# A change to a kernel

A Trainium2 kernel in Tile for eight cores. Each change is traced through the code before it is run; then its result is given, and at the end why.

## The inputs

From the reference program:

~~~python
D_MODEL = 1024
BATCH = 1
SEQ = 512
DEPTH = 1
PLE_DIM = 256
M_HEADS = 4
M_HEAD_DIM = 128
M_WIDTH = M_HEADS * M_HEAD_DIM
M_CONV = 4
M_CHUNK = 64
DA_HEADS = 4
DA_HEAD_DIM = 64
DA_V_DIM = 2 * DA_HEAD_DIM
DA_QK_WIDTH = DA_HEADS * 2 * DA_HEAD_DIM
DA_WIDTH = DA_HEADS * DA_V_DIM
Q_BLOCK = 128
REL_BUCKETS = 32
REL_MAX_DIST = 128
D_FF = 2816
FFN_CONV = 3
N_BRANCHES = 2
EPS = 1e-6
NEG_BIG = -1e30
SPLITS = (M_WIDTH, M_WIDTH, M_WIDTH, M_WIDTH, M_HEADS, M_HEADS,
          DA_QK_WIDTH, DA_QK_WIDTH, DA_WIDTH, N_BRANCHES * D_MODEL)
IN_COLS = sum(SPLITS)
kernel_name = "hybrid_mlstm_diffattn_convffn_block"
_first_inputs = setup_float32
~~~

The reference program's inputs, by name, type and shape, before any split over the cores:

~~~text
x: bfloat16 [1, 512, 1024]
p: bfloat16 [1, 1, 512, 256]
rel_bias: bfloat16 [32, 4]
norm_mix_g: bfloat16 [1, 1024]
w_in: bfloat16 [1, 1024, 5640]
b_if: bfloat16 [1, 8]
m_conv_w: bfloat16 [1, 4, 1024]
m_conv_b: bfloat16 [1, 1024]
m_norm_g: bfloat16 [1, 512]
da_lambda: bfloat16 [1, 4, 64]
da_norm_g: bfloat16 [1, 512]
w_br_m: bfloat16 [1, 512, 1024]
w_br_d: bfloat16 [1, 512, 1024]
w_out: bfloat16 [1, 1024, 1024]
norm_ffn_g: bfloat16 [1, 1024]
w_up: bfloat16 [1, 1024, 5632]
ffn_conv_w: bfloat16 [1, 3, 5632]
ffn_conv_b: bfloat16 [1, 5632]
w_down: bfloat16 [1, 2816, 1024]
norm_ple_g: bfloat16 [1, 1024]
w_ple_gate: bfloat16 [1, 1024, 1024]
w_ple: bfloat16 [1, 256, 1024]
norm_final_g: bfloat16 [1024]
~~~

## The kernel

This version passes the check below. Parts that the changes do not touch are left out, as marked.

~~~python
import math
import numpy as np
import concourse.bass as bass
from concourse import mybir
from concourse.libnrt import ArmIdentity
from concourse.kernels.custom_comms import mesh
F32 = mybir.dt.float32
BF = mybir.dt.bfloat16
H = mybir.dt.float16
A = mybir.ActivationFunctionType
O = mybir.AluOpType
X = mybir.AxisListType.X
G8 = [list(range(8))]
EPS = 1e-6
YS = 0.125
AS = 0.0625
HS = 0.0625
def input_shard_spec():
    return {"p": (None, None, ("core_a", "core_b", "hbm"), None)}
def _buckets():
    n = np.arange(512)
    me = 16
    nf = np.maximum(n, 1).astype(np.float32)
    large = me + (np.log(nf / np.float32(me)) / np.float32(math.log(128 / me)) * np.float32(16)).astype(np.int32)
    large = np.minimum(large, 31)
    return np.where(n < me, n, large)
def kernel(tc, ins, outs):
    nc = tc.nc
    V, S, P, T, SY = nc.vector, nc.scalar, nc.gpsimd, nc.tensor, nc.sync
# ... lines 30 to 51 left out
    ohd = nc.inline_tensor(oh, name="ohd")
    bscr = nc.dram_tensor("bscr", [128 * 640], BF, kind="Internal")
    from contextlib import ExitStack
    ctx = ExitStack()
    with ctx:
        sb = ctx.enter_context(tc.sbuf_pool(name="sb", bufs=1))
        sm = ctx.enter_context(tc.sbuf_pool(name="sm", bufs=1))
        def tl(shape, dt, name, tag=None):
            return sb.tile(shape, dt, name=name, tag=tag or name)
        def ld(dst, src):
            SY.dma_start(out=dst, in_=src)
        wz = tl([128, 512], BF, "wz")
        V.memset(wz[:], 0.0)
        expo = tl([128, 4], F32, "expo")
# ... lines 66 to 74 left out
        xt = tl([128, 4, 1024], BF, "xt")
# ... lines 76 to 81 left out
        ohs = tl([33, 640], H, "ohs")
        rb = tl([33, 1], BF, "rb")
        V.memset(rb[32:33, :], -1e30)
        xo = tl([128, 512], BF, "xo")
        gffn = tl([128, 512], BF, "gffn")
# ... lines 87 to 98 left out
        recv1 = tl([128, 8, 192], H, "recv1")
        idb = tl([8, 8], BF, "idb")
        gmix = tl([128, 8], BF, "gmix")
        gmixB = tl([128, 8, 128], BF, "gmixB")
        id16, sel16, idA = k16[:, 0:128], k16[:, 128:192], k16[:, 192:320]
        id32, blk32, tri32 = k32[:, 0:128], k32[:, 128:256], k32[:, 256:384]
        msk32 = k32[:, 384:512]
        idbf = kbf[:]
        w8 = tl([128, 8, 8], BF, "w8")
        b8 = tl([128, 8], BF, "b8")
        cwr = tl([8, 128], BF, "cwr")
        cbr = tl([1, 2, 128], BF, "cbr")
        gm = tl([128, 128], BF, "gm")
        bv = tl([128, 640], BF, "bv", "x1")
        BT = tl([128, 512], BF, "BT", "x1g")
        lv = tl([128, 4, 64], BF, "lv")
        gd = tl([128, 128], BF, "gd")
        rbB = tl([33, 128], BF, "rbB")
        h4 = pid & 3
        off = h4 * 128 + ((pid >> 2) & 1) * 2056
        ET = mybir.EngineType
        tiny = tl([128, 1], F32, "tiny")
        S.activation(tiny[:], expo[:, 0:1], A.Ln, scale=-2.0)
        with tc.manual_schedule(engines={ET.SP}):
            ld(xt[:, 0, :], ins["x"][0, 0:128, :])
            ld(k16[:], c16d[:, :])
            ld(ohs[:], ohd[:, :])
            ld(rb[0:32, :], ins["rel_bias"][:, bass.ds(h4, 1)])
            for i in range(1, 4):
                ld(xt[:, i, :], ins["x"][0, i * 128:(i + 1) * 128, :])
            ld(gmix[:], ins["norm_mix_g"][0].rearrange("(k p) -> p k", p=128))
        def ldmix(j):
            ld(wmix[:, :, j * 128:(j + 1) * 128], w_in[:, :, bass.ds(off + j * 512, 128)])
        def ldrest():
            for j in range(2):
                ld(wg[:, :, j * 128:(j + 1) * 128], w_in[:, :, bass.ds(pid * 128 + 3592 + j * 1024, 128)])
            for b, nm in enumerate(("w_br_m", "w_br_d")):
                for q in range(2):
                    ld(wbr[:, b * 4 + q * 2:b * 4 + q * 2 + 2, :], ins[nm][0].rearrange("(k p) c -> p k c", p=128)[:, q * 2:q * 2 + 2, :])
            for h in range(2):
                ld(xo[h * 64:(h + 1) * 64, :], ins["x"][0, bass.ds(pid * 64, 64), h * 512:(h + 1) * 512])
                ld(gffn[h * 64:(h + 1) * 64, :], ins["norm_ffn_g"][0:1, h * 512:(h + 1) * 512].broadcast_to([64, 512]))
            for b in range(4):
                ld(wo[:, b * 2:b * 2 + 2, :], ins["w_out"][0].rearrange("(k p) c -> p k c", p=128)[:, b * 2:b * 2 + 2, :])
        def dummies(pw, n):
            for _ in range(n):
                T.matmul(pw[:], wz[:, 0:128], wz[:], start=True, stop=True)
        def phase1(sp, ptile, pv, hook):
            xns, pts = [], []
            for i in range(4):
                xns.append(sp.tile([128, 1024], H, name=f"xn{i}"))
            def stat(i):
                st = sts[i]
                V.tensor_scalar(st[:, 1:2], st[:, 0:1], 1.0 / 1024, EPS, O.mult, O.add)
                P.tensor_tensor(st[:, 2:3], st[:, 1:2], expo[:, 0:1], O.pow)
            def xn(i):
                V.tensor_scalar(xns[i][:], xt[:, i, :], sts[i][:, 2:3], None, O.mult)
            def tr(i):
                pt = ptile()
                for k in range(8):
                    T.transpose(pt[:, k, :], xns[i][:, k * 128:(k + 1) * 128], id16)
                pts.append(pt)
            def ev(i):
                V.tensor_tensor(hT[:, :, i * 128:(i + 1) * 128], pts[i][:], gmixB[:], O.mult)
            stat(0)
            xn(0)
            tr(0)
            stat(1)
            xn(1)
            tr(1)
            stat(2)
            V.tensor_copy(gmixB[:], gmix[:].unsqueeze(2).broadcast_to([128, 8, 128]))
            V.tensor_copy(idb[:], id16[0:8, 0:8])
            hook(0)
            ev(0)
            vproj(pv, 0)
            stat(3)
            xn(2)
            tr(2)
            ev(1)
            vproj(pv, 1)
            xn(3)
            ev(2)
            tr(3)
            hook(1)
            vproj(pv, 2)
            ev(3)
            hook(2)
        def vproj(pv, tt):
            for k in range(8):
                T.matmul(pv[:, tt, :], hT[:, k, tt * 128:(tt + 1) * 128], wmix[:, k, 256:384], start=k == 0, stop=k == 7)
        def gmm(pgt, b, s4):
            s = b * 4 + s4
            for k in range(8):
                T.matmul(pgt[0:64, s4, :], hT[:, k, s * 64:(s + 1) * 64], wg[:, k, 0:128], start=k == 0, stop=k == 7)
                T.matmul(pgt[64:128, s4, :], hT[:, k, s * 64:(s + 1) * 64], wg[:, k, 128:256], start=k == 0, stop=k == 7)
        def gact(sp, pgt, b, E):
            tg = sp.tile([128, 4, 128], F32, name="tg", bufs=2)
            S.activation(tg[:], pgt[:], A.Tanh, scale=0.5)
            E.tensor_scalar(send1[:, b * 4:b * 4 + 4, 64:192], tg[:], 1.0, 0.5, O.add, O.mult)
        def mlstm():
            with tc.tile_pool(name="psm", bufs=1, space=bass.MemoryType.PSUM) as ps, tc.sbuf_pool(name="spm", bufs=1) as sp:
                wif = sp.tile([128, 8, 2], BF, name="wif")
                bif32 = sp.tile([128, 2], F32, name="bif32")
                cw = sp.tile([128, 8], F32, name="cw")
                dg = sp.tile([128, 8, 128], H, name="dg")
                pq_ = lambda name, shape, dt=F32: ps.tile(shape, dt, name=name, tag="pq", bufs=2)
                small = lambda name, shape, dt=F32: ps.tile(shape, dt, name=name, tag="small")
                pv = ps.tile([128, 4, 128], F32, name="pv", tag="gv")
                pre = [sp.tile([128, 515], H, name=f"pre{j}") for j in range(2)]
                v1 = sp.tile([128, 4, 129], H, name="v1")
                lfp = sp.tile([128, 4], F32, name="lfp")
                dt_ = sp.tile([128, 1], F32, name="dt_")
                for j in range(2):
                    V.memset(pre[j][:, 0:3], 0.0)
                V.memset(v1[:, :, 128:129], 1.0)
                V.memset(lfp[:, 0:1], 0.0)
                def pifm(tts):
                    for tt in tts:
                        for k in range(8):
                            T.matmul(pif[:, tt, :], hT[:, k, tt * 128:(tt + 1) * 128], wif[:, k, :], start=k == 0, stop=k == 7)
                def hook(n):
                    if n == 1:
                        pcw = small("pcw", [128, 8], BF)
                        T.transpose(pcw[:], cwr[:], idb[:])
                        S.copy(cw[:], pcw[:])
                        for j in range(8):
                            S.activation(dg[:, j, :], id16, A.Copy, scale=cw[:, j:j + 1])
                        for j in range(2):
                            V.tensor_copy(wif[:, :, j:j + 1], w8[:, :, bass.ds(h4 + 4 * j, 1)])
                            V.tensor_copy(bif32[:, j:j + 1], b8[:, bass.ds(h4 + 4 * j, 1)])
                phase1(sp, lambda: pq_("pt", [128, 8, 128], H), pv, hook)
                pif = small("pif", [128, 4, 2])
                pifm(range(4))
                z = sp.tile([128, 4], F32, name="z")
                V.tensor_scalar(z[:], pif[:, :, 1], bif32[:, 1:2], None, O.add)
                nz = sp.tile([128, 4], F32, name="nz")
                V.scalar_tensor_tensor(nz[:], z[:], -1.0, z[:], O.mult, O.min)
                az = sp.tile([128, 4], F32, name="az")
                P.tensor_tensor(az[:], ebase[:], nz[:], O.pow)
                S.activation(az[:], az[:], A.Ln, bias=1.0)
                iz = sp.tile([128, 4], F32, name="iz")
                V.tensor_scalar(iz[:], pif[:, :, 0], bif32[:, 0:1], None, O.add)
                S.activation(dt_[:], az[:, 0:1], A.Tanh)
                def proj(pq, j, ks):
                    for k in ks:
                        T.matmul(pq[:], wmix[:, k, j * 128:(j + 1) * 128], hT[:, k, :], start=k == 0, stop=k == 7)
                pq0 = pq_("pq0", [128, 512])
                proj(pq0, 0, range(8))
                S.copy(pre[0][:, 3:515], pq0[:])
                lf = sp.tile([128, 4], F32, name="lf")
                V.scalar_tensor_tensor(lf[:], z[:], 0.0, az[:], O.min, O.subtract)
                V.tensor_copy(lfp[:, 1:2], lf[:, 0:1])
                V.tensor_tensor(lfp[:, 2:3], lf[:, 0:1], lf[:, 1:2], O.add)
                V.tensor_tensor(lfp[:, 3:4], lfp[:, 2:3], lf[:, 2:3], O.add)
                vproj(pv, 3)
                S.copy(v1[:, :, 0:128], pv[:])
                pF = small("pF", [128, 4])
                T.matmul(pF[:], tri32, lf[:], start=True, stop=False)
                T.matmul(pF[:], ones32[:], lfp[:], start=False, stop=True)
                Fs = sp.tile([128, 4], F32, name="Fs")
                V.tensor_copy(Fs[:], pF[:])
                ng = sp.tile([128, 4], F32, name="ng")
                V.tensor_tensor(ng[:], Fs[:], iz[:], O.subtract)
                pq1 = pq_("pq1", [128, 512])
                proj(pq1, 1, range(3))
                pgr = small("pgr", [1, 512])
                for tt in range(4):
                    T.transpose(pgr[:, tt * 128:(tt + 1) * 128], ng[:, tt:tt + 1], id32)
                nMr = sp.tile([1, 512], F32, name="nMr")
                V.tensor_tensor_scan(nMr[:], pgr[:], zrow[:], 0.0, O.min, O.min)
                g = sp.tile([128, 4], F32, name="g")
                V.tensor_scalar(g[:], ng[:], -1.0, None, O.mult)
                proj(pq1, 1, range(3, 8))
                S.copy(pre[1][:, 3:515], pq1[:])
                def conv(j):
                    pc = pq_("pc", [128, 512])
                    T.matmul(pc[:], cbr[:, j, :], onerow[:], start=True, stop=False)
                    for t in range(4):
                        T.matmul(pc[:], dg[:, j * 4 + t, :], pre[j][:, t:t + 512], start=False, stop=t == 3)
                    return pc
                def silu(j, pc):
                    th = sp.tile([128, 512], F32, name="th", bufs=2)
                    S.activation(th[:], pc[:], A.Tanh, scale=0.5)
                    q2 = sp.tile([128, 512], H, name=f"q2{j}")
                    V.scalar_tensor_tensor(q2[:], th[:], 1.0, pc[:], O.add, O.mult)
                    return q2
                pc0 = conv(0)
                pM = ps.tile([128, 512], F32, name="pM", tag="pM")
                T.matmul(pM[:], ones32[0:1, :], nMr[:], start=True, stop=True)
                q2 = silu(0, pc0)
                pc1 = conv(1)
                pMt = small("pMt", [128, 4])
                for tt in range(4):
                    T.transpose(pMt[:, tt:tt + 1], nMr[:, tt * 128:(tt + 1) * 128], id32[0:1, 0:1])
                Ds = [sp.tile([128, 512 - 128 * st], H, name=f"D{st}") for st in range(4)]
                nMd = sp.tile([128, 4, 128], F32, name="nMd")
                V.tensor_tensor(nMd[:], pM[:].rearrange("p (a b) -> p a b", a=4), msk32.unsqueeze(1).broadcast_to([128, 4, 128]), O.add)
                def dexp(st):
                    if st < 3:
                        S.activation(Ds[st][:, 128:], pM[:, (st + 1) * 128:512], A.Exp, bias=g[:, st:st + 1])
                def dexpd(st):
                    S.activation(Ds[st][:, 0:128], nMd[:, st, :], A.Exp, bias=g[:, st:st + 1])
                dexp(0)
                dexpd(0)
                k2 = silu(1, pc1)
                pg0 = ps.tile([128, 4, 128], F32, name="pgt", tag="gv")
                gmm(pg0, 0, 0)
                gmm(pg0, 0, 1)
                dexp(1)
                dexpd(1)
                dexp(2)
                dexpd(2)
                dexpd(3)
                em = sp.tile([128, 4], F32, name="em")
                V.tensor_tensor(em[:], pMt[:], Fs[:], O.subtract)
                S.activation(em[:], em[:], A.Exp)
                Ps = []
                def score(st):
                    L = 512 - 128 * st
                    pS = pq_("pS", [128, 512])
                    T.matmul(pS[:, 0:L], k2[:, st * 128:(st + 1) * 128], q2[:, st * 128:512], start=True, stop=True)
                    Pt = sp.tile([128, L], H, name=f"P{st}")
                    V.scalar_tensor_tensor(Pt[:], pS[:, 0:L], 128 ** -0.5 / 4, Ds[st][:], O.mult, O.mult)
                    Ps.append(Pt)
                po = ps.tile([128, 4, 128], F32, name="po", tag="md")
                def oproj(tt):
                    for k in range(8):
                        T.matmul(po[:, tt, :], hT[:, k, tt * 128:(tt + 1) * 128], wmix[:, k, 384:512], start=k == 0, stop=k == 7)
                num = [ps.tile([128, 2, 256], F32, name=f"num{j}", tag=f"num{j}") for j in range(2)]
                rs = sp.tile([128, 4], F32, name="rs")
                dn = sp.tile([128, 4], F32, name="dn")
                ss = sp.tile([128, 4], F32, name="ss")
                cc = (1.0 / (0.5 * YS)) ** 2
                def nums(j):
                    for tt in (2 * j, 2 * j + 1):
                        for st in range(tt + 1):
                            T.matmul(num[j][:, tt - 2 * j, 0:129], Ps[st][:, (tt - st) * 128:(tt - st + 1) * 128], v1[:, st, :], start=st == 0, stop=st == tt)
                    for tt in (2 * j, 2 * j + 1):
                        jq = sp.tile([128, 128], F32, name="jq", bufs=2)
# ... lines 339 to 343 left out
                    V.scalar_tensor_tensor(ss[:, c], ss[:, c], cc / 128, dn[:, c], O.mult, O.add)
                    P.tensor_tensor(rs[:, c], ss[:, c], expo[:, c], O.pow)
                oproj(0)
                score(0)
# ... lines 348 to 355 left out
                tho = sp.tile([128, 4, 128], F32, name="tho")
                S.activation(tho[:], po[:], A.Tanh, scale=0.5)
                sgo = sp.tile([128, 4, 128], H, name="sgo")
                V.scalar_tensor_tensor(sgo[:], tho[:], 1.0, gm[:].unsqueeze(1).broadcast_to([128, 4, 128]), O.add, O.mult)
                gmm(pg0, 0, 2)
                gmm(pg0, 0, 3)
                gact(sp, pg0, 0, P)
                pg1 = ps.tile([128, 4, 128], F32, name="pgt1", tag="pM")
                for s4 in range(4):
                    gmm(pg1, 1, s4)
                py = small("py", [128, 512], H)
                for tt in range(4):
                    y = sp.tile([128, 128], H, name="y", bufs=4)
                    V.scalar_tensor_tensor(y[:], num[tt // 2][:, tt % 2, 0:128], rs[:, tt:tt + 1], sgo[:, tt, :], O.mult, O.mult)
                    T.transpose(py[:, tt * 128:(tt + 1) * 128], y[:], id16)
                V.tensor_copy(send1[:, :, 0:64], py[:].rearrange("p (s r) -> p s r", s=8))
                gact(sp, pg1, 1, V)
        def diffattn():
            with tc.tile_pool(name="psd", bufs=1, space=bass.MemoryType.PSUM) as ps, tc.sbuf_pool(name="spd", bufs=1) as sp:
                lam = sp.tile([128, 1], F32, name="lam")
                pv = ps.tile([128, 4, 128], F32, name="pv", tag="po", bufs=2)
                dl = sp.tile([128, 1], F32, name="dl")
                def hook(n):
                    if n == 1:
                        S.activation(dl[:], expo[:, 0:1], A.Exp)
                phase1(sp, lambda: ps.tile([128, 8, 128], H, name="pt", tag="s1", bufs=2), pv, hook)
                lp = sp.tile([128, 2, 64], F32, name="lp")
                lvv = lv[:].rearrange("p (a b) d -> p a b d", b=2)
                V.tensor_tensor(lp[:], lvv[:, :, 0, :], lvv[:, :, 1, :], O.mult)
                ls = sp.tile([128, 2], F32, name="ls")
                V.reduce_sum(ls[:], lp[:], X)
                S.activation(ls[:], ls[:], A.Exp)
                V.scalar_tensor_tensor(lam[:], ls[:, 1:2], 0.2, ls[:, 0:1], O.subtract, O.subtract)
                dv = sp.tile([128, 4, 128], H, name="dv")
                qT = sp.tile([128, 512], H, name="qT")
                kT = sp.tile([128, 512], H, name="kT")
                for j in range(2):
                    pq = ps.tile([128, 512], F32, name="pqd", tag="s1", bufs=2)
                    for k in range(8):
                        T.matmul(pq[:], wmix[:, k, j * 128:(j + 1) * 128], hT[:, k, :], start=k == 0, stop=k == 7)
                    if j == 0:
                        vproj(pv, 3)
                        S.copy(dv[:], pv[:])
                        V.tensor_scalar(qT[:], pq[:], 0.125, None, O.mult)
                    else:
                        S.copy(kT[:, 0:256], pq[:, 0:256])
                        V.tensor_copy(kT[:, 256:512], pq[:, 256:512])
                cc = (1.0 / (0.8 * YS)) ** 2
                def smm(tt):
                    L = 128 * (tt + 1)
                    p12 = []
                    for j in range(2):
                        pS = ps.tile([128, 512], F32, name=f"pS{j}", tag=f"s{j+1}", bufs=2)
                        T.matmul(pS[:, 0:L], id16, BT[:, 512 - L:512], start=True, stop=False)
                        p12.append(pS)
                    for j in range(2):
                        T.matmul(p12[j][:, 0:L], qT[j * 64:j * 64 + 64, tt * 128:(tt + 1) * 128], kT[j * 64:j * 64 + 64, 0:L], start=False, stop=True)
                    return p12
                def smax(tt, p12):
                    L = 128 * (tt + 1)
                    nm = sp.tile([128, 2], F32, name="nm", bufs=4)
                    l12 = sp.tile([128, 2], F32, name="l12", bufs=4)
                    es = []
                    for j in range(2):
                        V.tensor_reduce(nm[:, j:j + 1], p12[j][:, 0:L], X, O.max, negate=True)
                        e = sp.tile([128, 512], H, name=f"e{j}", bufs=4)
                        S.activation(e[:, 0:L], p12[j][:, 0:L], A.Exp, bias=nm[:, j:j + 1], accum_out=l12[:, j:j + 1])
                        es.append(e)
                    return es, l12
                def diag(l12):
                    r12 = sp.tile([128, 2], F32, name="r12", bufs=4)
                    V.reciprocal(r12[:], l12[:])
                    dd = sp.tile([128, 2, 128], H, name="dd", bufs=2)
                    V.tensor_scalar(dd[:, 0, :], id16, r12[:, 0:1], None, O.mult)
                    V.tensor_scalar(dd[:, 1, :], id16, r12[:, 1:2], lam[:], O.mult, O.mult)
                    return dd
                def probT(tt, es, dd):
                    pa = ps.tile([128, 512], F32, name="pa", tag="pa")
                    for st in range(tt + 1):
                        c = slice(st * 128, (st + 1) * 128)
                        for j in range(2):
                            T.matmul(pa[:, c], es[j][:, c], dd[:, j, :], start=j == 0, stop=j == 1)
                    return pa
                def evT(tt, pa):
                    L = 128 * (tt + 1)
                    aT = sp.tile([128, 512], H, name="aT", bufs=2)
                    V.tensor_copy(aT[:, 0:L], pa[:, 0:L])
                    return aT
                def av(tt, aT):
                    po = ps.tile([128, 128], F32, name="po", tag="po", bufs=2)
                    for st in range(tt + 1):
                        T.matmul(po[:], aT[:, st * 128:(st + 1) * 128], dv[:, st, :], start=st == 0, stop=st == tt)
                    return po
                def ssq(po):
                    jk = sp.tile([128, 128], F32, name="jk", bufs=2)
                    ss = sp.tile([128, 2], F32, name="ssd", bufs=4)
                    S.activation(jk[:], po[:], A.Square, accum_out=ss[:, 0:1])
                    return ss
                def srs(ss):
                    V.tensor_scalar(ss[:, 0:1], ss[:, 0:1], cc / 128, cc * EPS, O.mult, O.add)
                    P.tensor_tensor(ss[:, 1:2], ss[:, 0:1], expo[:, 0:1], O.pow)
                def fin_y(po, ss):
                    y = sp.tile([128, 128], H, name="yd", bufs=4)
                    V.scalar_tensor_tensor(y[:], po[:], ss[:, 1:2], gd[:], O.mult, O.mult)
                    return y
                p3 = smm(3)
                p2 = smm(2)
                e3, l3 = smax(3, p3)
                e2, l2 = smax(2, p2)
                pg0 = ps.tile([128, 4, 128], F32, name="pgt", tag="g")
                for s4 in range(3):
                    gmm(pg0, 0, s4)
                d3 = diag(l3)
                p1 = smm(1)
                pa3 = probT(3, e3, d3)
                gmm(pg0, 0, 3)
                e1, l1 = smax(1, p1)
                a3 = evT(3, pa3)
# ... lines 474 to 476 left out
                o3 = av(3, a3)
                gact(sp, pg0, 0, P)
                e0, l0 = smax(0, p0)
                ss3 = ssq(o3)
                a2 = evT(2, pa2)
                d1 = diag(l1)
                srs(ss3)
                pg1 = ps.tile([128, 4, 128], F32, name="pgt", tag="g")
                gmm(pg1, 1, 0)
                pa1 = probT(1, e1, d1)
                o2 = av(2, a2)
                gmm(pg1, 1, 1)
                ss2 = ssq(o2)
                a1 = evT(1, pa1)
# ... lines 491 to 494 left out
                o1 = av(1, a1)
                gmm(pg1, 1, 2)
                gmm(pg1, 1, 3)
                ss1 = ssq(o1)
                a0 = evT(0, pa0)
# ... lines 500 to 502 left out
                ss0 = ssq(o0)
                gact(sp, pg1, 1, P)
                srs(ss0)
                y1 = fin_y(o1, ss1)
                y0 = fin_y(o0, ss0)
                py = ps.tile([128, 512], H, name="pyy", tag="s1", bufs=2)
                for tt, y in ((3, y3), (2, y2), (1, y1), (0, y0)):
                    T.transpose(py[:, tt * 128:(tt + 1) * 128], y[:], id16)
                V.tensor_copy(send1[:, :, 0:64], py[:].rearrange("p (s r) -> p s r", s=8))
                dummies(ps.tile([128, 512], F32, name="pwe", tag="s2", bufs=2), 16)
        order = {ET.SP, ET.PE, ET.DVE, ET.Activation}
        sts = [sm.tile([128, 4], F32, name=f"sx{i}") for i in range(4)]
        junk = [tl([128, 1024], BF, "junk", "prod")] * 2
        with tc.tile_pool(name="ps0", bufs=1, space=bass.MemoryType.PSUM) as ps0:
            pw = ps0.tile([128, 512], F32, name="pw")
            pb = [ps0.tile([128, 512], F32, name=f"pb{j}") for j in range(2)]
            with tc.manual_schedule(engines=order):
                V.tensor_copy(rbB[:], rb[:].broadcast_to([33, 128]))
                dummies(pw, 5)
                T.matmul(pb[0][:], rbB[:], ohs[:, 0:512], start=True, stop=True)
                T.matmul(pb[1][:, 0:128], rbB[:], ohs[:, 512:640], start=True, stop=True)
                dummies(pw, 3)
                for i in range(4):
                    S.activation(junk[i % 2][:], xt[:, i, :], A.Square, accum_out=sts[i][:, 0:1])
                S.copy(bv[:, 0:512], pb[0][:])
                S.copy(bv[:, 512:640], pb[1][:, 0:128])
                ldmix(2)
                for jj in range(2):
                    ld(cwr[jj * 4:jj * 4 + 4, :], ins["m_conv_w"][0][:, bass.ds(h4 * 128 + 512 * jj, 128)])
                ld(w8[:], w_in[:, :, 2048:2056])
                ld(b8[:], ins["b_if"][0:1, :].broadcast_to([128, 8]))
                ldmix(0)
                for jj in range(2):
                    ld(cbr[:, jj, :], ins["m_conv_b"][0:1, bass.ds(h4 * 128 + 512 * jj, 128)])
                ld(bscr[:].rearrange("(p f) -> p f", p=128), bv[:])
                ldmix(1)
                ld(BT[:], bass.AP(bscr, 127, [[639, 128], [1, 512]]))
                ld(lv[:], ins["da_lambda"][0:1].broadcast_to([128, 4, 64]))
                ld(k32[:], c32d[:, :])
                ld(kbf[:], cbd[:, :])
                ldmix(3)
                ld(gd[:], ins["da_norm_g"][0:1, bass.ds(h4 * 128, 128)].broadcast_to([128, 128]))
                ld(gm[:], ins["m_norm_g"][0:1, bass.ds(h4 * 128, 128)].broadcast_to([128, 128]))
                ldrest()
        side = [ArmIdentity(k, n=128).logical % 8 >= 4 for k in range(128)]
        alike, span = [], {0}
        for x in range(1, 128):
            if x not in span and all(side[k] == side[k ^ x] for k in range(128)):
                alike.append(x)
                span |= {y ^ x for y in span}
        order1 = {ET.PE, ET.DVE, ET.Activation}
        for arm in tc.SwitchCoreId([ET.SP, ET.PE, ET.DVE, ET.Activation, ET.Pool], n=128, alike=alike):
            with tc.manual_schedule(engines=order1):
                if side[arm]:
                    diffattn()
                else:
                    mlstm()
        mesh.tile_mesh_alltoall_device(tc, recv1[:], send1[:], replica_groups=G8)
        ps2 = ctx.enter_context(tc.tile_pool(name="ps2", bufs=1, space=bass.MemoryType.PSUM))
        pw2 = ps2.tile([128, 512], F32, name="pw2")
        def warm(n, rhs):
            for _ in range(n):
                T.matmul(pw2[:], wz[:, 0:128], rhs, start=True, stop=True)
        V.tensor_copy(wu[0:1, 0:1, 0:1], recv1[0:1, 0:1, 0:1])
        V.tensor_copy(wpl[0:1, 0:1, 0:1], recv1[0:1, 0:1, 0:1])
        w_up = ins["w_up"][0].rearrange("(k p) c -> p k c", p=128)
        wdn = ins["w_down"][0]
        with tc.manual_schedule(engines={mybir.EngineType.SP}):
            for kq in range(2):
                for j in (1, 0):
                    ld(wu[:, kq * 4:kq * 4 + 4, j * 352:(j + 1) * 352], w_up[:, kq * 4:kq * 4 + 4, bass.ds(pid * 352 + 2816 * j, 352)])
            for j in range(2):
                ld(fcr[0:3, j * 352:(j + 1) * 352], ins["ffn_conv_w"][0][:, bass.ds(pid * 352 + 2816 * j, 352)])
                ld(fcr[3:4, j * 352:(j + 1) * 352], ins["ffn_conv_b"][0:1, bass.ds(pid * 352 + 2816 * j, 352)])
            ld(pr[:], ins["p"][0, 0])
            for h in range(2):
                ld(gple[h * 64:(h + 1) * 64, :], ins["norm_ple_g"][0:1, h * 512:(h + 1) * 512].broadcast_to([64, 512]))
                ld(gfin[h * 64:(h + 1) * 64, :], ins["norm_final_g"][h * 512:(h + 1) * 512].unsqueeze(0).broadcast_to([64, 512]))
            ld(wpl[:], ins["w_ple"][0].rearrange("(k p) c -> p k c", p=128))
            ld(wd[:, 0:2, :], wdn[bass.ds(pid * 352, 256), :].rearrange("(k p) c -> p k c", p=128))
            ld(wd[0:96, 2, :], wdn[bass.ds(pid * 352 + 256, 96), :])
        big = lambda name, w=512: ps2.tile([128, w], F32, name=name, tag="big", bufs=5)
        dgl = tl([128, 1], F32, "dgl")
        S.activation(dgl[:], recv1[:, 0, 0:1], A.Gelu_apprx_tanh)
        order3 = {ET.PE, ET.DVE, ET.Activation}
        prod = tl([128, 1024], H, "prod")
        mxT = tl([128, 8, 64], H, "mxT")
        pmx = [ps2.tile([128, 4, 64], F32, name=f"pmx{i}", tag=("tr", "small")[i]) for i in range(2)]
        x1 = tl([128, 512], F32, "x1")
        x1g = tl([128, 512], F32, "x1g")
        st1 = sm.tile([128, 4], F32, name="st1")
# ... lines 594 to 596 left out
        jk = sm.tile([128, 256], F32, name="jkr", bufs=2)
        hv = lambda t: [t[:, 0:256], t[:, 256:512]]
        def rstd(st, halves, shadow):
            pst = ps2.tile([128, 1], F32, name="pst", tag="small")
            for c in range(2):
                S.activation(jk[:], halves[c], A.Square, accum_out=st[:, c:c + 1])
                T.matmul(pst[:], blk32, st[:, c:c + 1], start=c == 0, stop=c == 1)
            shadow()
            V.tensor_scalar(st[:, 2:3], pst[:], 1.0 / 1024, EPS, O.mult, O.add)
            P.tensor_tensor(st[:, 3:4], st[:, 2:3], expo[:, 0:1], O.pow)
            return st[:, 3:4]
        with tc.manual_schedule(engines=order3):
            warm(6, wz[:])
            pab = [big("pab") for _ in range(2)]
            for hh in range(2):
                for k in range(4):
                    T.matmul(pab[hh][0:64, :], recv1[:, k, 0:64], wbr[:, k, hh * 512:(hh + 1) * 512], start=k == 0, stop=k == 3)
                    T.matmul(pab[hh][64:128, :], recv1[:, 4 + k, 0:64], wbr[:, 4 + k, hh * 512:(hh + 1) * 512], start=k == 0, stop=k == 3)
            for hh in range(2):
                for q in range(2):
                    V.tensor_tensor(prod[:, hh * 512 + q * 256:hh * 512 + q * 256 + 256].rearrange("p (a b) -> p a b", a=2),
                                    pab[hh][:, q * 256:q * 256 + 256].rearrange("p (a b) -> p a b", a=2),
                                    recv1[:, hh * 4 + q * 2:hh * 4 + q * 2 + 2, 64:192], O.mult)
                    for k in (hh * 4 + q * 2, hh * 4 + q * 2 + 1):
                        T.matmul(pmx[hh][:, k - 4 * hh, :], prod[:, k * 128:(k + 1) * 128], sel16, start=True, stop=True)
                S.copy(mxT[:, hh * 4:hh * 4 + 4, :], pmx[hh][:])
            pz = [big("pz", 256) for _ in range(2)]
            for kq in range(2):
# ... lines 625 to 629 left out
            for c in range(2):
                V.scalar_tensor_tensor(hv(x1)[c], pz[c][:], 1.0 / YS, hv(xo)[c], O.mult, O.add)
            r1 = rstd(st1, hv(x1), lambda: V.tensor_tensor(x1g[:], x1[:], gffn[:], O.mult))
            warm(3, prod[:, 0:512])
            ph2 = [ps2.tile([128, 256], H, name=f"ph2{c}", tag=("tr", "small")[c]) for c in range(2)]
            V.tensor_scalar(hv(h2)[0], hv(x1g)[0], r1, None, O.mult)
            S.activation(hv(h2)[1], hv(x1g)[1], A.Copy, scale=r1)
            for c in range(2):
                for j in range(2):
                    T.transpose(ph2[c][:, j * 128:(j + 1) * 128], h2[:, c * 256 + j * 128:c * 256 + (j + 1) * 128], id16)
            V.tensor_copy(send2[0][:], ph2[0][:])
            V.tensor_copy(send2[1][:], ph2[1][:])
        with tc.collective(replica_groups=G8, shared_outs=[recv2[0][:], recv2[1][:]], sems=2) as cc_:
            for c in range(2):
                cc_.remote_dma_broadcast_einops(recv2[c][:], send2[c][:], remote_sem=cc_.sems[c], repeat="R p f -> S p R f")
# ... lines 645 to 652 left out
        ir1 = sm.tile([128, 1], F32, name="ir1")
        x1h = tl([128, 512], H, "x1h", "prod")
        x1l = tl([128, 512], H, "x1l", "mxT")
        with tc.manual_schedule(engines=order3):
            pfc = ps2.tile([128, 6, 4], BF, name="pfc", tag="small")
            for i, (c0, cn) in enumerate(mt):
                T.transpose(pfc[0:cn, i, :], fcr[:, c0:c0 + cn], idb[0:4, 0:4])
            ppT = ps2.tile([128, 2, 64], BF, name="ppT", tag="tr")
# ... lines 661 to 687 left out
        def up(part, i, mid=None):
            cn = mt[i][1]
            c0 = part * 352 + mt[i][0]
            pu = big("pu")
            for kk in range(8):
                j, h = kk // 2, kk % 2
                T.matmul(pu[0:cn, :], wu[:, h * 4 + j, c0:c0 + cn], recv2[j // 2][:, :, (j % 2) * 128 + h * 64:(j % 2) * 128 + h * 64 + 64], start=kk == 0, stop=kk == 7)
            return pu
        def convdve(pu, mi, cn):
            yg = sm.tile([128, 512], F32, name="yg", bufs=3)
            S.activation(yg[0:cn, :], pu[0:cn, :], A.Identity, scale=fcw[0:cn, mi, 2:3], bias=fcw[0:cn, mi, 3:4])
            V.scalar_tensor_tensor(yg[0:cn, 1:512], pu[0:cn, 0:511], fcw[0:cn, mi, 1:2], yg[0:cn, 1:512], O.mult, O.add)
            V.scalar_tensor_tensor(yg[0:cn, 2:512], pu[0:cn, 0:510], fcw[0:cn, mi, 0:1], yg[0:cn, 2:512], O.mult, O.add)
            return yg
        send3 = [tl([128, 8, 256], H, f"send3{c}", "wmix" if c == 0 else "wg") for c in range(2)]
        recv3 = [tl([128, 8, 256], H, f"recv3{c}", "xt" if c == 0 else None) for c in range(2)]
        def down(pd, s, c, i):
            cn = mt[i][1]
            for h in range(2):
                o = h * 512 + c * 256
                T.matmul(pd[h * 64:(h + 1) * 64, :], act[0:cn, i, s * 64:(s + 1) * 64], wd[0:cn, i, o:o + 256], start=i == 0, stop=i == 2)
        def dstore(pd, s, c):
            if s % 2:
                V.tensor_copy(send3[c][:, s, :], pd[:])
            else:
                S.copy(send3[c][:, s, :], pd[:])
        vp = [sm.tile([128, 514], H, name=f"vp{j}") for j in range(2)]
        for j in range(2):
            V.memset(vp[j][:, 0:2], 0.0)
        with tc.manual_schedule(engines={ET.PE}):
            for i in range(2):
# ... lines 719 to 721 left out
                gel = sm.tile([128, 512], H, name="gel", bufs=2)
# ... lines 723 to 728 left out
            gel = sm.tile([128, 512], H, name="gel", bufs=2)
# ... lines 730 to 742 left out
            for q in range(2):
                pvc = ps2.tile([128, 256], F32, name=f"pvc{q}", tag=("tr", "small")[q])
# ... lines 745 to 769 left out
        st2 = sm.tile([128, 4], F32, name="st2")
        sc2 = sm.tile([128, 1], F32, name="sc2")
# ... lines 772 to 774 left out
        st3 = sm.tile([128, 4], F32, name="st3")
        fin = tl([128, 512], BF, "fin")
        with tc.manual_schedule(engines=order3):
# ... lines 778 to 781 left out
            phg = [ps2.tile([128, 256], H, name=f"phg{c}", tag=("tr", "pw2")[c]) for c in range(2)]
            pst = ps2.tile([128, 1], F32, name="pst2", tag="small")
            pz2 = [big("pz2", 256) for _ in range(2)]
            def plemm(c, j0):
                for jj in (j0, j0 + 1):
                    for kh in range(2):
                        for h in range(2):
                            o = h * 512 + c * 256
                            T.matmul(pz2[c][h * 64:(h + 1) * 64, :], hgT[:, jj * 128 + kh * 64:jj * 128 + kh * 64 + 64], wpg[:, kh * 4 + jj, o:o + 256], start=jj == 0 and kh == 0, stop=jj == 3 and kh == 1)
            def sum2(c):
                for r in range(8):
                    T.matmul(px2[c][:], idA, recv3[c][:, r, :], start=False, stop=r == 7)
                V.tensor_tensor(hv(hg)[c], px2[c][:], hv(gr)[c], O.mult)
                S.activation(jk[:], px2[c][:], A.Square, accum_out=st2[:, c:c + 1])
            def hgt(c):
                for j in range(2):
                    T.transpose(phg[c][:, j * 128:(j + 1) * 128], hg[:, (2 * c + j) * 128:(2 * c + j + 1) * 128], id16)
                V.tensor_copy(hv(hgT)[c], phg[c][:])
                V.tensor_tensor(hv(base)[c], px2[c][:], hv(pwh)[c], O.add)
            def psum2(c):
                T.matmul(pst[:], blk32, st2[:, c:c + 1], start=c == 0, stop=c == 1)
# ... lines 803 to 828 left out
~~~

## The check

Each version is built for the chip and then run in the instruction-level simulator with its race detector on. The run must end, and the outputs must be finite and agree with the reference within bounds. A version can fail by a data race, a semaphore race, a deadlock, NaN or inf, wrong values, a read of memory that it has not written, or a refusal by the build. The simulator fills memory that was never written with NaN and refuses most reads of bytes that still belong to an earlier tile. Tile gives a tile its slot at its first write; tiles of one tag take their slots in the order in which the code first writes them, while other ready work may be reordered; a deadlock over slots is found when the kernel is built. The race detector takes semaphore waits and drains, with what follows from them, as order. Queue order serves between TensorE's matmuls and transposes, except in the row-tile case below; on another engine it does not order a compute instruction's write after an earlier compute instruction's read, whatever the distance. It also counts as data races, when nothing orders them, two engines on one PSUM bank and 32-partition quadrant, reads included; two matmuls from different row tiles of one tiling mode into one bank and quadrant; and two Pool instructions in which different Q7 cores both read or both write the same 16 partitions, the cores being counted from each operand's start partition. A wait on an engine's compute instruction covers its earlier compute instructions. Most reads of SBUF or PSUM bytes last written under another tensor's name are refused, padding included.

## Change 1, to the kernel above

~~~diff
--- before.py
+++ after.py
@@ -114,6 +114,8 @@
         lv = tl([128, 4, 64], BF, "lv")
         gd = tl([128, 128], BF, "gd")
         rbB = tl([33, 128], BF, "rbB")
+        wif = tl([128, 8, 2], BF, "wif")
+        bif32 = tl([128, 2], F32, "bif32")
         h4 = pid & 3
         off = h4 * 128 + ((pid >> 2) & 1) * 2056
         ET = mybir.EngineType
@@ -122,11 +124,11 @@
         with tc.manual_schedule(engines={ET.SP}):
             ld(xt[:, 0, :], ins["x"][0, 0:128, :])
             ld(k16[:], c16d[:, :])
-            ld(ohs[:], ohd[:, :])
-            ld(rb[0:32, :], ins["rel_bias"][:, bass.ds(h4, 1)])
             for i in range(1, 4):
                 ld(xt[:, i, :], ins["x"][0, i * 128:(i + 1) * 128, :])
             ld(gmix[:], ins["norm_mix_g"][0].rearrange("(k p) -> p k", p=128))
+            ld(ohs[:], ohd[:, :])
+            ld(rb[0:32, :], ins["rel_bias"][:, bass.ds(h4, 1)])
         def ldmix(j):
             ld(wmix[:, :, j * 128:(j + 1) * 128], w_in[:, :, bass.ds(off + j * 512, 128)])
         def ldrest():
@@ -143,10 +145,16 @@
         def dummies(pw, n):
             for _ in range(n):
                 T.matmul(pw[:], wz[:, 0:128], wz[:], start=True, stop=True)
-        def phase1(sp, ptile, pv, hook):
-            xns, pts = [], []
+        def phase1(sp, ps0, pv):
+            pw = ps0.tile([128, 512], F32, name="pw")
+            pb = [ps0.tile([128, 512], F32, name=f"pb{j}") for j in range(2)]
+            sts, xns, pts = [], [], []
             for i in range(4):
+                sts.append(sp.tile([128, 4], F32, name=f"st{i}"))
                 xns.append(sp.tile([128, 1024], H, name=f"xn{i}"))
+            def sq(i):
+                junk = sp.tile([128, 1024], BF, name="junk")
+                S.activation(junk[:], xt[:, i, :], A.Square, accum_out=sts[i][:, 0:1])
             def stat(i):
                 st = sts[i]
                 V.tensor_scalar(st[:, 1:2], st[:, 0:1], 1.0 / 1024, EPS, O.mult, O.add)
@@ -154,12 +162,15 @@
             def xn(i):
                 V.tensor_scalar(xns[i][:], xt[:, i, :], sts[i][:, 2:3], None, O.mult)
             def tr(i):
-                pt = ptile()
+                pt = ps0.tile([128, 8, 128], H, name="pt", bufs=2)
                 for k in range(8):
                     T.transpose(pt[:, k, :], xns[i][:, k * 128:(k + 1) * 128], id16)
                 pts.append(pt)
             def ev(i):
                 V.tensor_tensor(hT[:, :, i * 128:(i + 1) * 128], pts[i][:], gmixB[:], O.mult)
+            for i in range(4):
+                sq(i)
+            dummies(pw, 9)
             stat(0)
             xn(0)
             tr(0)
@@ -169,7 +180,11 @@
             stat(2)
             V.tensor_copy(gmixB[:], gmix[:].unsqueeze(2).broadcast_to([128, 8, 128]))
             V.tensor_copy(idb[:], id16[0:8, 0:8])
-            hook(0)
+            V.tensor_copy(rbB[:], rb[:].broadcast_to([33, 128]))
+            T.matmul(pb[0][:], rbB[:], ohs[:, 0:512], start=True, stop=True)
+            T.matmul(pb[1][:, 0:128], rbB[:], ohs[:, 512:640], start=True, stop=True)
+            S.copy(bv[:, 0:512], pb[0][:])
+            S.copy(bv[:, 512:640], pb[1][:, 0:128])
             ev(0)
             vproj(pv, 0)
             stat(3)
@@ -180,10 +195,11 @@
             xn(3)
             ev(2)
             tr(3)
-            hook(1)
             vproj(pv, 2)
+            for j in range(2):
+                V.tensor_copy(wif[:, :, j:j + 1], w8[:, :, bass.ds(h4 + 4 * j, 1)])
+                V.tensor_copy(bif32[:, j:j + 1], b8[:, bass.ds(h4 + 4 * j, 1)])
             ev(3)
-            hook(2)
         def vproj(pv, tt):
             for k in range(8):
                 T.matmul(pv[:, tt, :], hT[:, k, tt * 128:(tt + 1) * 128], wmix[:, k, 256:384], start=k == 0, stop=k == 7)
@@ -198,13 +214,11 @@
             E.tensor_scalar(send1[:, b * 4:b * 4 + 4, 64:192], tg[:], 1.0, 0.5, O.add, O.mult)
         def mlstm():
             with tc.tile_pool(name="psm", bufs=1, space=bass.MemoryType.PSUM) as ps, tc.sbuf_pool(name="spm", bufs=1) as sp:
-                wif = sp.tile([128, 8, 2], BF, name="wif")
-                bif32 = sp.tile([128, 2], F32, name="bif32")
                 cw = sp.tile([128, 8], F32, name="cw")
                 dg = sp.tile([128, 8, 128], H, name="dg")
                 pq_ = lambda name, shape, dt=F32: ps.tile(shape, dt, name=name, tag="pq", bufs=2)
                 small = lambda name, shape, dt=F32: ps.tile(shape, dt, name=name, tag="small")
-                pv = ps.tile([128, 4, 128], F32, name="pv", tag="gv")
+                pv = gv
                 pre = [sp.tile([128, 515], H, name=f"pre{j}") for j in range(2)]
                 v1 = sp.tile([128, 4, 129], H, name="v1")
                 lfp = sp.tile([128, 4], F32, name="lfp")
@@ -217,17 +231,11 @@
                     for tt in tts:
                         for k in range(8):
                             T.matmul(pif[:, tt, :], hT[:, k, tt * 128:(tt + 1) * 128], wif[:, k, :], start=k == 0, stop=k == 7)
-                def hook(n):
-                    if n == 1:
-                        pcw = small("pcw", [128, 8], BF)
-                        T.transpose(pcw[:], cwr[:], idb[:])
-                        S.copy(cw[:], pcw[:])
-                        for j in range(8):
-                            S.activation(dg[:, j, :], id16, A.Copy, scale=cw[:, j:j + 1])
-                        for j in range(2):
-                            V.tensor_copy(wif[:, :, j:j + 1], w8[:, :, bass.ds(h4 + 4 * j, 1)])
-                            V.tensor_copy(bif32[:, j:j + 1], b8[:, bass.ds(h4 + 4 * j, 1)])
-                phase1(sp, lambda: pq_("pt", [128, 8, 128], H), pv, hook)
+                pcw = small("pcw", [128, 8], BF)
+                T.transpose(pcw[:], cwr[:], idb[:])
+                S.copy(cw[:], pcw[:])
+                for j in range(8):
+                    S.activation(dg[:, j, :], id16, A.Copy, scale=cw[:, j:j + 1])
                 pif = small("pif", [128, 4, 2])
                 pifm(range(4))
                 z = sp.tile([128, 4], F32, name="z")
@@ -302,7 +310,7 @@
                 dexp(0)
                 dexpd(0)
                 k2 = silu(1, pc1)
-                pg0 = ps.tile([128, 4, 128], F32, name="pgt", tag="gv")
+                pg0 = gv
                 gmm(pg0, 0, 0)
                 gmm(pg0, 0, 1)
                 dexp(1)
@@ -370,15 +378,13 @@
                     T.transpose(py[:, tt * 128:(tt + 1) * 128], y[:], id16)
                 V.tensor_copy(send1[:, :, 0:64], py[:].rearrange("p (s r) -> p s r", s=8))
                 gact(sp, pg1, 1, V)
+                dummies(ps.tile([128, 512], F32, name="pwe", tag="md"), 8)
         def diffattn():
             with tc.tile_pool(name="psd", bufs=1, space=bass.MemoryType.PSUM) as ps, tc.sbuf_pool(name="spd", bufs=1) as sp:
                 lam = sp.tile([128, 1], F32, name="lam")
-                pv = ps.tile([128, 4, 128], F32, name="pv", tag="po", bufs=2)
+                pv = gv
                 dl = sp.tile([128, 1], F32, name="dl")
-                def hook(n):
-                    if n == 1:
-                        S.activation(dl[:], expo[:, 0:1], A.Exp)
-                phase1(sp, lambda: ps.tile([128, 8, 128], H, name="pt", tag="s1", bufs=2), pv, hook)
+                S.activation(dl[:], expo[:, 0:1], A.Exp)
                 lp = sp.tile([128, 2, 64], F32, name="lp")
                 lvv = lv[:].rearrange("p (a b) d -> p a b d", b=2)
                 V.tensor_tensor(lp[:], lvv[:, :, 0, :], lvv[:, :, 1, :], O.mult)
@@ -462,7 +468,7 @@
                 p2 = smm(2)
                 e3, l3 = smax(3, p3)
                 e2, l2 = smax(2, p2)
-                pg0 = ps.tile([128, 4, 128], F32, name="pgt", tag="g")
+                pg0 = gv
                 for s4 in range(3):
                     gmm(pg0, 0, s4)
                 d3 = diag(l3)
@@ -481,7 +487,7 @@
                 a2 = evT(2, pa2)
                 d1 = diag(l1)
                 srs(ss3)
-                pg1 = ps.tile([128, 4, 128], F32, name="pgt", tag="g")
+                pg1 = gv
                 gmm(pg1, 1, 0)
                 pa1 = probT(1, e1, d1)
                 o2 = av(2, a2)
@@ -509,23 +515,13 @@
                 for tt, y in ((3, y3), (2, y2), (1, y1), (0, y0)):
                     T.transpose(py[:, tt * 128:(tt + 1) * 128], y[:], id16)
                 V.tensor_copy(send1[:, :, 0:64], py[:].rearrange("p (s r) -> p s r", s=8))
-                dummies(ps.tile([128, 512], F32, name="pwe", tag="s2", bufs=2), 16)
+                dummies(ps.tile([128, 512], F32, name="pwe", tag="s2", bufs=2), 18)
         order = {ET.SP, ET.PE, ET.DVE, ET.Activation}
-        sts = [sm.tile([128, 4], F32, name=f"sx{i}") for i in range(4)]
-        junk = [tl([128, 1024], BF, "junk", "prod")] * 2
-        with tc.tile_pool(name="ps0", bufs=1, space=bass.MemoryType.PSUM) as ps0:
-            pw = ps0.tile([128, 512], F32, name="pw")
-            pb = [ps0.tile([128, 512], F32, name=f"pb{j}") for j in range(2)]
+        psg = tc.tile_pool(name="psg", bufs=1, space=bass.MemoryType.PSUM)
+        gctx = ExitStack()
+        gv = gctx.enter_context(psg).tile([128, 4, 128], F32, name="gv")
+        with tc.tile_pool(name="ps0", bufs=1, space=bass.MemoryType.PSUM) as ps0, tc.sbuf_pool(name="sp0", bufs=1) as sp0:
             with tc.manual_schedule(engines=order):
-                V.tensor_copy(rbB[:], rb[:].broadcast_to([33, 128]))
-                dummies(pw, 5)
-                T.matmul(pb[0][:], rbB[:], ohs[:, 0:512], start=True, stop=True)
-                T.matmul(pb[1][:, 0:128], rbB[:], ohs[:, 512:640], start=True, stop=True)
-                dummies(pw, 3)
-                for i in range(4):
-                    S.activation(junk[i % 2][:], xt[:, i, :], A.Square, accum_out=sts[i][:, 0:1])
-                S.copy(bv[:, 0:512], pb[0][:])
-                S.copy(bv[:, 512:640], pb[1][:, 0:128])
                 ldmix(2)
                 for jj in range(2):
                     ld(cwr[jj * 4:jj * 4 + 4, :], ins["m_conv_w"][0][:, bass.ds(h4 * 128 + 512 * jj, 128)])
@@ -534,6 +530,7 @@
                 ldmix(0)
                 for jj in range(2):
                     ld(cbr[:, jj, :], ins["m_conv_b"][0:1, bass.ds(h4 * 128 + 512 * jj, 128)])
+                phase1(sp0, ps0, gv)
                 ld(bscr[:].rearrange("(p f) -> p f", p=128), bv[:])
                 ldmix(1)
                 ld(BT[:], bass.AP(bscr, 127, [[639, 128], [1, 512]]))
@@ -557,6 +554,7 @@
                     diffattn()
                 else:
                     mlstm()
+        gctx.close()
         mesh.tile_mesh_alltoall_device(tc, recv1[:], send1[:], replica_groups=G8)
         ps2 = ctx.enter_context(tc.tile_pool(name="ps2", bufs=1, space=bass.MemoryType.PSUM))
         pw2 = ps2.tile([128, 512], F32, name="pw2")
@@ -606,7 +604,6 @@
             P.tensor_tensor(st[:, 3:4], st[:, 2:3], expo[:, 0:1], O.pow)
             return st[:, 3:4]
         with tc.manual_schedule(engines=order3):
-            warm(6, wz[:])
             pab = [big("pab") for _ in range(2)]
             for hh in range(2):
                 for k in range(4):
~~~

### Trace

1. The hunks in order.
   - `wif` and `bif32` become `sb` tiles, 32 B and 8 B per partition.
   - The loads of `ohs` and `rb` move behind `xt` 1..3 and `gmix` on SP.
   - `phase1(sp, ps0, pv)` makes `pw`, `pb`, `sts`, `xns`, `junk` and `pt` (2 slots), and takes in the squares, 9 dummies, the bias matmuls and the `bv` copies; hooks go.
   - The `wif`/`bif32` copies sit between `vproj(pv, 2)` and `ev(3)`.
   - `mlstm`: `pv` and `pg0` become `gv`; the `pcw`/`cw`/`dg` work starts the arm; 8 dummies go to tag `md` at the end.
   - `diffattn`: `pv`, `pg0` and `pg1` become `gv`; `dl` starts the arm; 18 dummies for 16.
   - Pool `psg` holds `gv` from before `ps0` until `gctx.close()` after the arms. `phase1` runs once, before the switch.
   - `warm(6, wz[:])` goes.

2. PSUM space. In `ps0`: `pw` 1, `pb0` and `pb1` 2, `pt` 2 (8·128·2 B = 2048 B, one bank each), total 5; with `gv` (4·128·4 = 2048 B) it is 6. In `psm`: `pq` 2, `small`, `pM`, `md`, `num0`, `num1` give 7, plus `gv` 8. In `psd`: `po` 2, `s1` 2, `s2` 2, `pa` 1 give 7, plus `gv` 8. The Trainium skill's PSUM page gives 8 banks per partition. Both arms fit exactly. The pools nest last in, first out: `ps0` closes, an arm's pool opens and closes, then `gctx.close()`, then `ps2`.

3. SBUF. `xns` (4·2048 B) leave the arm pools for `sp0`, with `junk` 2 KiB and four small `st` tiles. `sp0` closes before the arms open, so `spm` and `spd` shrink. Growth outside is two padded tiles, so no sum is needed. The old `junk` had shared tag `prod`; `prod` and `x1h` still make that tag, and `prod` is written before its reads.

4. Do the names `st1`, `st2`, `st3` clash with the later `sm` tiles? The new ones live in `sp0` and share no pool or tag with `sm`. Names such as `pgt` and `pv` already recur in different pools.

5. Can the two `pt` slots stall? `tr(0)` takes slot 0 and `tr(1)` slot 1. `ev(0)` reads slot 0, and `tr(2)` follows it in the code; `ev(1)` frees slot 1 before `tr(3)`. On PE the order is dummies, tr0, tr1, `pb` matmuls, vproj0, tr2, vproj1, tr3, vproj2. On DVE it is stat0, xn0, stat1, xn1, stat2, `gmixB`, `idb`, `rbB`, ev0, stat3, xn2, ev1, xn3, ev2, the `wif` copies, ev3. No cycle.

6. ACT in that block runs squares 0..3, then the `bv` copies. The copies need the `pb` matmuls, which need `rbB` on DVE, behind `stat(2)`, which needs square 2, earlier on ACT. `junk` has one slot, and each new `junk` follows only an earlier write by ACT; nobody reads it. Tile emits the completion wait. No cycle here either.

7. SP: can `phase1` wait for a load queued behind something that waits for `phase1`? `vproj` for tiles 0..2 reads `wmix[:, k, 256:384]`, loaded by `ldmix(2)`. `w8` and `b8` are loaded before the call too, and `ohs`, `rb`, `gmix` in the first SP block. The first blocking entry is the load to `bscr`, which waits for `bv`; the items behind it (`ldmix(1)`, `BT`, `k32`, `ldmix(3)`) are read only in the arms or after them. It closes on the position of `phase1(sp0, ps0, gv)` after the `cbr` loads.

8. Does every new read find its bytes? `rb` has rows 0..31 from DMA and row 32 from `V.memset`. `rbB` is written whole on 33 partitions. `pb[1]` is written and read only in 0:128. `wif` gets both columns, j = 0 and 1, from `w8` indices h4 and h4+4 (at most 7); `bif32` likewise. `sts` column 0 comes from ACT, 1 from DVE, 2 from Pool, each read after its write. `bv` is filled by two copies, 512+128 = 640.

9. Pool work: `stat` runs four `pow` instructions over 128 partitions from partition 0. Operands and output start on the same partition, so each Q7 core keeps to its own 16 partitions, as the Trainium skill's GPSIMD page states. No cross-core clash.

10. `gv` as accumulator. `vproj` for tt = 0, 1, 2 runs k = 0..7 with `start` at k = 0. A start clears the bits of the whole bank, but the previous tt is finished, and its data stays. In the arm, tt = 3 does the same, and then `S.copy(v1[:, :, 0:128], pv[:])` or `S.copy(dv[:], pv[:])` reads four written quarters. No other group is open in that bank: `pif` is in `small`, and the projections are in `pq` or `s1`.

11. Reuse of `gv` by the gates. `mlstm`: `gmm(pg0, 0, 0)` comes after the `v1` copy; being one tile, the write after read is tracked by Tile and PE waits for ACT. The halves 0:64 and 64:128 lie in different quadrants, so their starts do not clear each other. `diffattn`: `pg0` is written for s4 0..3 and read by the Tanh in `gact`; `gmm(pg1, 1, 0)` follows in the code and waits for that Tanh. The Tanh needs nothing from `pg1`. The former tag `g` had one slot, so the same wait existed. No overlap of PE write and ACT read in one bank.

12. Removed hooks. `small` is now first written as `pcw`, then `pif`, `pF`, `pgr`, `pMt`, `py`. `T.transpose(pcw[:], cwr[:], idb[:])` has `cwr` loaded and `idb` copied in `phase1`; `S.copy(cw[:], pcw[:])` frees the slot before `pifm`. `dg` is used first in `conv(0)`, later. `dl` reads `expo` only.

13. Tag `po` loses `pv`: o3, o2, o1, o0 share two slots. o1 needs o3 released and o0 needs o2 released, the same demand as before; lines 491 to 494 and 500 to 502, which hold those releases, are left out. Tag `md` gets `pwe` after `po`, whose reader `tho` comes earlier; `pwe` is never read, and its writes are plain PE dummies on `wz`.

14. Across the switch: `hT`, `gv`, `wif`, `idb` are written outside and read inside the arms. `xt`, `wmix` and `BT` already crossed it, and Tile tracks producers by tile. Arm tiles on the bytes or banks of `sp0` and `ps0` wait for those pools' last readers, such as `ev(3)` on `pt`. `h4` on DVE is an expression already used on that engine. `warm(6)` only wrote `pw2`; `warm(3, prod[:, 0:512])` still writes that tile first.

15. Nothing found fails. The riskiest new access is the one bank `gv`, shared by values and both gate halves across the switch; it closes on the copy `S.copy(dv[:], pv[:])` and on the Tanh in `gact`, each preceding the next `gmm` on the same tile. The residual doubt is how the builder treats a PSUM tile living across the arms. The forecast is that the version passes.

Verdict before the run: it passes the check (chance of passing: 85 in 100).

### Result

The version passed the check.

## Why change 1 passed

A near version read memory that it had not written, or went out of bounds:

~~~text
concourse.bass_interp.WorkerFailure: Worker process crashed during simulation: 1 (exit code 1), 2 (exit code 1), 3 (exit code 1), 4 (exit code 1), 5 (exit code 1), 6 (exit code 1), 7 (exit code 1), 8 (exit code 1)
Worker 1 raised RuntimeError: Attempt to read data for sbuf tensor wmix_123 (id: 16) accessed memory that's uninitialized
(The other workers' errors are in this exception's `raised`, and on stderr.)
~~~

From that version to this one:

~~~diff
--- before.py
+++ after.py
@@ -523,5 +523,4 @@
         with tc.tile_pool(name="ps0", bufs=1, space=bass.MemoryType.PSUM) as ps0, tc.sbuf_pool(name="sp0", bufs=1) as sp0:
             with tc.manual_schedule(engines=order):
-                phase1(sp0, ps0, gv)
                 ldmix(2)
                 for jj in range(2):
@@ -532,4 +531,5 @@
                 for jj in range(2):
                     ld(cbr[:, jj, :], ins["m_conv_b"][0:1, bass.ds(h4 * 128 + 512 * jj, 128)])
+                phase1(sp0, ps0, gv)
                 ld(bscr[:].rearrange("(p f) -> p f", p=128), bv[:])
                 ldmix(1)
~~~

What the near version got wrong is where `phase1(sp0, ps0, gv)` stands among the loads. Its `vproj(pv, 0)` to `vproj(pv, 2)` multiply by `wmix[:, k, 256:384]`, and only `ldmix(2)` writes those columns. In code order `ldmix(2)`, the `w8` and `b8` loads and `ldmix(0)` come before the call, so Tile sees the DMA write first and makes PE wait for it.

The near version calls `phase1` before `ldmix(2)`. Tile traces dependencies in the order the code states them, so the reads then have no earlier writer to wait for, and the later load becomes a write that follows the reads. Its run crashed on all eight workers; the one error printed, worker 1's, is a read of `wmix_123` that was uninitialized. The message does not name the reading instruction, but in `phase1` only the `vproj` matmuls read `wmix`, and the arms' reads stand after every load of it. `w8` and `b8`, read by the `wif` and `bif32` copies, would have been unwritten too.

The other end holds as well: `ld(bscr[:]...)` reads `bv`, which `phase1` fills, and stands after the call.

The deciding rule is that Tile makes a read depend only on writes already traced; the refusal of unwritten bytes comes from the check and the message.

The trace in hindsight. Step 7 decided it: it names `ldmix(2)`, `w8` and `b8` as loaded before the call, and the near version's message bears on exactly that position. The recounts agree: 6 banks with `ps0`, 8 in each arm with `gv`, and 128 + 512 columns of `bv`.

Step 13 rested partly on left-out lines for the releases of tag `po`, and said so. The doubt in step 15, a PSUM tile that lives across the arms, is settled for the build and the simulator; a chip was not run. Step 15 ranked `gv` as the riskiest access, while the near version broke at `wmix`, which step 7 had closed.

To carry over. When compute is moved ahead into a block of loads, list every tile it reads and check that the load of those very columns stands earlier in the code, since Tile orders a read only after writes it has already traced.
